# A change to a kernel

A Trainium2 kernel in Tile for eight cores. Each change is traced through the code before it is run; then its result is given, and at the end why.

## The inputs

From the reference program:

~~~python
D_MODEL = 2048
BATCH = 1
SEQ = 256
DEPTH = 1
HEAD_DIM = 128
N_HEADS = D_MODEL // HEAD_DIM
N_HEADS_SB = N_HEADS // 2
N_HEADS_DIL = N_HEADS - N_HEADS_SB
D_SB = N_HEADS_SB * HEAD_DIM
D_DIL = N_HEADS_DIL * HEAD_DIM
QKV_WIDTH = 3 * (D_SB + D_DIL)
DILATED_BRANCHES = ((128, 1), (512, 4), (2048, 16))
QUERY_BLOCK = 128
D_FF = 5504
CONV_WIDTH = 3
ROPE_THETA = 10000.0
RMS_EPS = 1e-6
kernel_name = 'hybrid_stickbreaking_dilated_convffn_layer'
_drawn_inputs = setup_float32
def setup_float32(seed: int = 0) -> dict:
    key = jax.random.key(0)
    ks = jax.random.split(key, 16)
    f32 = jnp.float32
    def gain(k, n):
        return 1.0 + 0.05 * jax.random.normal(k, (DEPTH, n), f32)
    return {
        'x': jax.random.normal(ks[0], (BATCH, SEQ, D_MODEL), f32),
        'pre_mix_gain': gain(ks[1], D_MODEL),
        'post_mix_gain': gain(ks[2], D_MODEL),
        'pre_ffn_gain': gain(ks[3], D_MODEL),
        'post_ffn_gain': gain(ks[4], D_MODEL),
        'w_in': jax.random.normal(ks[5], (DEPTH, D_MODEL, QKV_WIDTH), f32) * D_MODEL ** -0.5,
        'sb_out_gain': gain(ks[6], D_SB),
        'dil_out_gain': gain(ks[7], D_DIL),
        'w_out': jax.random.normal(ks[8], (DEPTH, D_SB + D_DIL, D_MODEL), f32) * (D_SB + D_DIL) ** -0.5,
        'w_up': jax.random.normal(ks[9], (DEPTH, D_MODEL, 2 * D_FF), f32) * D_MODEL ** -0.5,
        'conv_w': jax.random.normal(ks[10], (DEPTH, CONV_WIDTH, 2 * D_FF), f32) * CONV_WIDTH ** -0.5,
        'conv_b': 0.02 * jax.random.normal(ks[11], (DEPTH, 2 * D_FF), f32),
        'w_down': jax.random.normal(ks[12], (DEPTH, D_FF, D_MODEL), f32) * D_FF ** -0.5,
    }
def setup_float32(seed=0):
    import zlib
    import numpy as np
    out = dict(_drawn_inputs(seed))
    spreads = {}
    factors = {'conv_b': 3.435}
    for name, (base, spread) in spreads.items():
        noise = np.random.default_rng([zlib.crc32(name.encode()), seed]).standard_normal(out[name].shape)
        drawn = base * np.exp(spread * noise) if base else spread * noise
        out[name] = __import__('jax').numpy.asarray(drawn.astype(out[name].dtype))
    for name, factor in factors.items():
        out[name] = (out[name] * factor).astype(out[name].dtype)
    return out
def setup_inputs():
    return {k: jnp.asarray(v).astype(jnp.bfloat16) for k, v in setup_float32(0).items()}
~~~

## The kernel

This version passes the check below.

~~~python
import math
import numpy as np
import concourse.bass as bass
from concourse import mybir
BF = mybir.dt.bfloat16
F32 = mybir.dt.float32
I32 = mybir.dt.int32
ACT = mybir.ActivationFunctionType
ALU = mybir.AluOpType
AX = mybir.AxisListType
D = 2048
FF = 5504
FL = FF // 8
EPS = 1e-6
NEG = -1e30
CORES = ("core_a", "core_b", "hbm")
def input_shard_spec():
    return {
        "w_out": (None, None, CORES),
        "w_down": (None, None, CORES),
    }
def _bf16(a):
    import ml_dtypes
    return np.asarray(a, dtype=np.float32).astype(ml_dtypes.bfloat16)
def _constants():
    i = np.arange(128)
    kk, qq = i[:, None], i[None, :]
    def dil_count(d):
        ok = d >= 0
        return (ok & (d <= 128)).astype(int) + (ok & (d % 4 == 0)) + (ok & (d % 16 == 0))
    hi = np.zeros((2, 128, 2, 128), np.float32)
    lo = np.zeros((2, 128, 2, 128), np.float32)
    for b, d in enumerate([qq + 128 - kk, qq - kk]):
        hi[0, :, b] = np.where(d > 0, 0.0, NEG)
        c = dil_count(d)
        lg = np.where(c > 0, np.log(np.maximum(c, 1)), NEG).astype(np.float32)
        h = _bf16(lg).astype(np.float32)
        hi[1, :, b] = h
        lo[1, :, b] = np.where(c > 0, lg - h, 0.0)
    tri = np.where(kk >= qq, -1.0, 0.0)
    ones = np.ones((128, 1), np.float32)
    inv = 10000.0 ** (-np.arange(0, 128, 2, dtype=np.float32) / np.float32(128))
    ang = np.arange(256, dtype=np.float32)[None, :] * inv.astype(np.float32)[:, None]
    cos = np.concatenate([np.cos(ang), np.cos(ang)], 0)
    sin = np.concatenate([np.sin(ang), np.sin(ang)], 0)
    rot = np.zeros((128, 128), np.float32)
    for d in range(64):
        rot[d + 64, d] = -1.0
        rot[d, d + 64] = 1.0
    s = 128.0 ** -0.25
    per = []
    for t in range(2):
        sb, dl = float(t == 0), float(t == 1)
        per.append(np.concatenate([
            (cos if t else np.ones_like(cos)) * s, (sin if t else np.zeros_like(sin)) * s, rot, ones * sb, ones * dl, ones, ones,
            hi[t].reshape(128, 256), lo[t].reshape(128, 256), tri * sb,
        ], 1))
    per = np.stack([per[r // 4] for r in range(8)])
    for r in range(8):
        per[r, :, 642] = r % 2 == 0
        per[r, :, 643] = r % 2
    return _bf16(per), _bf16(np.eye(128))
def kernel(tc, ins, outs):
    nc = tc.nc
    out = outs[0]
    per_np, eye_np = _constants()
    per_d = nc.inline_tensor(per_np, name="per_core_tables")
    eye_d = nc.inline_tensor(eye_np, name="eye_table")
    WP = per_np.shape[2]
    sp, dve, act, pe, pool = nc.sync, nc.vector, nc.scalar, nc.tensor, nc.gpsimd
    from contextlib import ExitStack
    with ExitStack() as st:
        sb = st.enter_context(tc.sbuf_pool(name="sb", bufs=1))
        ps = st.enter_context(tc.psum_pool(name="ps", bufs=1))
        def T(shape, dt, name, tag=None):
            return sb.tile(shape, dt, name=name, **({"tag": tag} if tag else {}))
        def PS(shape, dt, name, bank):
            return ps.tile(shape, dt, name=name, tag=f"bank{bank}")
        HV = range(2)
        og = [T([128, 2, 8, 128], BF, f"og{h}") for h in HV]
        mg = [[T([128, 8, 128], BF, f"mg{h}{c}") for c in HV] for h in HV]
        sg1 = [T([8, 128], F32, f"sga{h}") for h in HV]
        sg2 = [T([8, 128], F32, f"sgb{h}") for h in HV]
        yg = [[T([128, 8, 256], BF, f"yg{h}{p}") for p in range(3)] for h in HV]
        fg = [T([128, 8, 256], BF, f"fg{h}") for h in HV]
        tg = [T([128, 8, 2], F32, f"tg{h}") for h in HV]
        xg = [b[:].rearrange("p i r t -> p (i r t)").rearrange("p (r c) -> p r c", r=8) for b in og]
        shared_bufs = og + mg[0] + mg[1] + sg1 + sg2 + yg[0] + yg[1] + fg + tg
        cc = st.enter_context(tc.collective(
            replica_groups=[list(range(8))], shared_outs=[b[:] for b in shared_bufs], sems=len(shared_bufs) + 6))
        sems = iter(cc.sems)
        def gather(dst, mine, rows=False):
            dst = dst[:]
            s = next(sems)
            inc = cc.remote_dma_broadcast_einops(dst, mine, remote_sem=s,
                                                 repeat="R p f -> S (R p) f" if rows else "R p f -> S p R f")
            trigger = cc.last_trigger
            cc.wait_inc(s, inc, acquire=[dst])
            return trigger
        eye = T([128, 128], BF, "eye")
        rowsA = T([40, 128], BF, "rowsA")
        act.dma_start(out=eye[:], in_=eye_d[:, :])
        act.dma_start(out=rowsA[0:16, :], in_=ins["pre_mix_gain"].rearrange("o (k p) -> (o k) p", p=128))
        act.dma_start(out=rowsA[16:32, :], in_=ins["pre_ffn_gain"].rearrange("o (k p) -> (o k) p", p=128))
        act.preload_act_table_set("natural_log_exp_and_others")
        x = ins["x"][0]
        xs = T([128, 2, 2048], BF, "xs", tag="xs")
        for c in range(4):
            sp.dma_start(out=xs[:, :, c * 512:(c + 1) * 512], in_=x.rearrange("(h p) c -> p h c", p=128)[:, :, c * 512:(c + 1) * 512])
        pid = sp.partition_id()
        c256 = pid * 256
        w_in = ins["w_in"][0].rearrange("(k p) c -> p k c", p=128)
        woff = (pid % 4) * 256 + (pid // 4) * 3072
        hoff = (pid % 4) * 256
        win = [T([128, 4, 3, 256], BF, f"win{k}", tag=f"w{k}") for k in range(4)]
        def load_win(kc, g):
            return sp.dma_start(out=win[kc][:, :, g, :], in_=w_in[:, kc * 4:kc * 4 + 4, bass.ds(woff + g * 1024, 256)])
        tab = T([128, WP], BF, "tab")
        per_r = per_d[bass.ds(pid, 1), :, :].rearrange("o p w -> (o p) w")
        for kc in range(4):
            for g in range(2):
                load_win(kc, g)
        sp.dma_start(out=tab[:, 0:644], in_=per_r[:, 0:644])
        load_win(0, 2)
        sp.dma_start(out=tab[:, 644:], in_=per_r[:, 644:])
        bulk = [load_win(kc, 2) for kc in range(1, 4)]
        for row, name, off in ((32, "post_mix_gain", c256), (34, "pre_ffn_gain", c256), (36, "sb_out_gain", hoff), (38, "dil_out_gain", hoff)):
            sp.dma_start(out=rowsA[row:row + 2, :], in_=ins[name][:, bass.ds(off, 256)].rearrange("o (k p) -> (o k) p", p=128))
        xo = T([128, 2, 256], BF, "xo")
        bulk.append(sp.dma_start(out=xo[:], in_=x.rearrange("(h p) c -> p h c", p=128)[:, :, bass.ds(c256, 256)]))
        def sync_after(i, j, why):
            tc.add_manual_dep(i.ins, j.ins.name, mybir.DependencyInfo(mybir.DependencyClass.Sync, mybir.DependencyReason.DATA), reason=why)
        def paced(depth=5, **kw):
            i = sp.dma_start(**kw)
            if len(bulk) >= depth:
                sync_after(i, bulk[-depth], "pace bulk loads")
            bulk.append(i)
            return i
        wo = T([128, 16, 256], BF, "wo", tag="xs")
        w_o = ins["w_out"][0].rearrange("(k p) c -> p k c", p=128)
        for i in range(4):
            paced(out=wo[:, i * 4:i * 4 + 4], in_=w_o[:, i * 4:i * 4 + 4])
        g3b = T([128, 256], BF, "g3b")
        sp.dma_start(out=g3b[:], in_=ins["post_ffn_gain"][:, bass.ds(c256, 256)].to_broadcast([128, 256]))
        rowsB = T([8, FL], BF, "rowsB")
        cw, cb = ins["conv_w"][0], ins["conv_b"]
        fo = pid * FL
        for g in range(2):
            o = fo + g * FF
            sp.dma_start(out=rowsB[g * 4:g * 4 + 3, :], in_=cw[:, bass.ds(o, FL)])
            sp.dma_start(out=rowsB[g * 4 + 3:g * 4 + 4, :], in_=cb[:, bass.ds(o, FL)])
        w_up = ins["w_up"][0].rearrange("(k p) c -> p k c", p=128)
        wuA = [T([128, 8, 752], BF, f"wuA{i}") for i in range(2)]
        wuB = [T([128, 8, 624], BF, f"wuB{i}") for i in range(2)]
        w_up_loads = []
        for grp in (((wuA, 0, 0, 0, 320), (wuB, 0, 1, 0, 256)), ((wuB, 256, 0, 320, 688),), ((wuA, 320, 1, 256, 688),)):
            for i in range(2):
                for dst, o, g, a, b in grp:
                    for k0 in range(0, 8, 2):
                        w_up_loads.append(paced(out=dst[i][:, k0:k0 + 2, o:o + b - a], in_=w_up[:, i * 8 + k0:i * 8 + k0 + 2, bass.ds(fo + g * FF + a, b - a)]))
        wdt = [T([128, 12, 256], BF, f"wd{i}", tag=f"w{i}") for i in range(4)]
        w_dn = ins["w_down"][0].rearrange("(r f) c -> f r c", r=8)
        tiles = [(0, 128), (128, 256), (320, 448), (448, 576), (576, 688), (256, 320)]
        for j in range(6):
            a, b = tiles[j]
            if j == 5:
                for r in range(2):
                    paced(depth=2, out=wdt[3][r * 64:r * 64 + 64, 4:8, :], in_=w_dn[a:b, r:8:2])
                break
            for r in range(0, 8, 4):
                i, e = divmod(j * 8 + r, 12)
                paced(depth=2, out=wdt[i][0:b - a, e:e + 4, :], in_=w_dn[a:b, r:r + 4])
        def wup(k, g, j):
            a, b = tiles[j]
            if j == 5:
                return wuA[k // 8][:, k % 8, 256:384]
            if g == 0:
                return wuA[k // 8][:, k % 8, a:b] if b <= 320 else wuB[k // 8][:, k % 8, a - 64:b - 64]
            return wuB[k // 8][:, k % 8, a:b] if b <= 256 else wuA[k // 8][:, k % 8, a + 64:b + 64]
        cosT, sinT, rotm, flags = tab[:, 0:256], tab[:, 256:512], tab[:, 512:640], tab[:, 640:644]
        m_hi, m_lo, tri = tab[:, 644:900], tab[:, 900:1156], tab[:, 1156:1284]
        E = mybir.EngineType
        st.enter_context(tc.manual_schedule(engines={E.PE, E.DVE, E.Activation, E.Pool}))
        warm = T([128, 512], BF, "warm")
        dve.memset(warm[:], 0.0)
        eyef = T([128, 128], F32, "eyef")
        ones256 = T([128, 256], BF, "ones256")
        pool.memset(ones256[:], 1.0)
        epsc = T([128, 1], F32, "epsc")
        pool.memset(epsc[:], EPS)
        onesm = T([128, 128], BF, "onesm")
        pool.memset(onesm[:], 1.0 / 128.0)
        ones8 = T([8, 128], F32, "ones8")
        pool.memset(ones8[:], 1.0 / D)
        usA = [T([128, 2, 130], F32, f"usA{j}") for j in range(6)]
        for j in range(6):
            pool.memset(usA[j][:, :, 0:2], 0.0)
        ys = [[T([128, 2, 128], BF, f"ys{h}{p}") for p in range(3)] for h in HV]
        for h in HV:
            pool.memset(ys[h][2][:], 0.0)
        pool.tensor_copy(eyef[:], eye[:])
        def keep_warm(n, bank):
            w = PS([128, 512], F32, "wps", bank)
            for _ in range(n):
                pe.matmul(w[:], lhsT=warm[:, 0:128], rhs=warm[:], start=True, stop=True)
        keep_warm(7, 3)
        gA = T([128, 40], F32, "gA")
        hT = T([128, 16, 256], BF, "hT", tag="hT")
        x2T = T([128, 16, 256], BF, "x2T", tag="x2T")
        sxp = T([128, 2, 4], F32, "sxp")
        junk = T([128, 512], BF, "junk")
        qk = [PS([128, 4, 128], F32, f"qk{h}", h) for h in HV]
        ptx = []
        def x2_chunk(q, kks=range(4)):
            for kk in kks:
                k = q * 4 + kk
                if q in (0, 3):
                    act.activation(x2T[:, k, :], ptx[q][:, kk, :], ACT.Copy, scale=gA[:, 16 + k:17 + k])
                else:
                    dve.tensor_scalar(out=x2T[:, k, :], in0=ptx[q][:, kk, :], scalar1=gA[:, 16 + k:17 + k], scalar2=None, op0=ALU.mult)
        for q in range(4):
            ptx.append(PS([128, 4, 256], BF, f"ptx{q}", 4 + q))
            for h in HV:
                for kk in range(4):
                    k = q * 4 + kk
                    pe.transpose(ptx[q][:, kk, h * 128:(h + 1) * 128], xs[:, h, k * 128:(k + 1) * 128], eye[:])
            if q == 0:
                pt = PS([128, 32], BF, "ptA", 2)
                pe.transpose(pt[:], rowsA[0:32, :], eye[0:32, 0:32])
                dve.tensor_copy(gA[:, 0:32], pt[:])
            for h in HV:
                act.activation(junk[:], xs[:, h, q * 512:(q + 1) * 512], ACT.Square, accum_out=sxp[:, h, q:q + 1])
            for kk in range(4):
                k = q * 4 + kk
                dve.tensor_scalar(out=hT[:, k, :], in0=ptx[q][:, kk, :], scalar1=gA[:, k:k + 1], scalar2=None, op0=ALU.mult)
        x2_chunk(0)
        def qk_mm(h, ks, gs=(0, 1)):
            for k in ks:
                for n in range(4):
                    i, g = divmod(n, 2)
                    if g not in gs:
                        continue
                    pe.matmul(qk[h][:, n, :], lhsT=win[k // 4][:, k % 4, g, i * 128:(i + 1) * 128], rhs=hT[:, k, h * 128:(h + 1) * 128],
                              start=(k == 0 and n == 0), stop=(k == 15 and n == 3))
        def v_mm(h, ks):
            for k in ks:
                pe.matmul(vp[h][:], lhsT=hT[:, k, h * 128:(h + 1) * 128], rhs=win[k // 4][:, k % 4, 2, :],
                          start=(k == 0), stop=(k == 15))
        sx = T([128, 2], F32, "sx")
        dve.reduce_sum(out=sx[:], in_=sxp[:], axis=AX.X)
        def rsqrt_mean(dst, src, tmp):
            act.activation(tmp, src, ACT.Ln, scale=1.0 / D, bias=epsc[:])
            return act.activation(dst, tmp, ACT.Exp, scale=-0.5)
        sxb = T([128, 256], F32, "sxb")
        r0b = T([128, 256], BF, "r0b")
        cosr = T([128, 256], BF, "cosr")
        sinr = T([128, 256], BF, "sinr")
        f32t = T([128, 256], F32, "f32t")
        keep_warm(3, 3)
        qk_mm(0, range(0, 4))
        qk_mm(1, range(0, 2))
        qk_mm(0, range(4, 8))
        spx = PS([128, 256], F32, "spx", 3)
        for h in HV:
            pe.matmul(spx[:, h * 128:(h + 1) * 128], lhsT=sx[:, h:h + 1].to_broadcast([128, 128]), rhs=eyef[:], start=True, stop=True)
        rsqrt_mean(r0b[:], spx[:], f32t[:])
        r0 = T([128, 2], F32, "r0")
        r0t = T([128, 2], F32, "r0t")
        qk_mm(0, range(8, 12))
        x2_chunk(1)
        x2_chunk(2)
        for g in range(2):
            qk_mm(0, range(12, 16), (g,))
        def each(name, shape, dt, tag=None):
            return [T(shape, dt, f"{name}{h}", tag=tag and f"{tag}{h}") for h in HV]
        q0, t1, t2 = each("q0_", [128, 4, 128], BF, "gl"), each("t1_", [128, 4, 128], BF, "ta"), each("t2_", [128, 4, 128], BF, "tb")
        qr = [T([128, 4, 128], BF, f"qr{h}") for h in HV]
        za, spl, P = ([T([128, 2, 1 + h, 128], dt, f"{n}{h}", tag=f"{n}{h}") for h in HV] for n, dt in (("za", F32), ("spl", BF), ("P", BF)))
        mx, dg, sq = each("mx", [128, 2], F32), each("dgm", [128, 2, 128], BF), each("sq", [128, 2, 2, 128], BF, "sq")
        d2, oT, vs = each("d2_", [128, 2, 128], F32), each("oT", [128, 2, 128], BF), each("vs", [128, 256], BF)
        TS = [slice(h * 128, (h + 1) * 128) for h in HV]
        isf = T([128, 4], F32, "isf")
        nall, ndil, dones, sones = (T([128, 128], BF, n) for n in ("nall", "ndil", "dones", "sones"))
        def bc(ap, n, at=1):
            shape = list(ap.shape)
            shape.insert(at, n)
            return ap.unsqueeze(at).to_broadcast(shape)
        def rope_a(h):
            act.activation(q0[h][:], qk[h][:], ACT.Copy)
            dve.tensor_tensor(out=t1[h][:], in0=q0[h][:], in1=bc(cosr[:, TS[h]], 4), op=ALU.mult)
        def rope_b(h, bank):
            rp = PS([128, 4, 128], F32, f"rp{h}", bank)
            pe.matmul(rp[:], lhsT=rotm, rhs=q0[h][:], start=True, stop=True)
            dve.tensor_tensor(out=t2[h][:], in0=rp[:], in1=bc(sinr[:, TS[h]], 4), op=ALU.mult)
            dve.tensor_tensor(out=qr[h][:], in0=t1[h][:], in1=t2[h][:], op=ALU.add)
        def scores(name, h, masks, bank):
            t = PS([128, 2, 1 + h, 128], F32, f"{name}{h}", bank)
            a = 0 if h else 128
            for n, m in enumerate(masks):
                pe.matmul(t[:].rearrange("p i b q -> p i (b q)"), lhsT=eye[:], rhs=bc(m[:, a:256], 2), start=(n == 0), stop=False)
            for i in HV:
                for b in range(1 + h):
                    pe.matmul(t[:, i, b, :], lhsT=qr[b][:, 2 * i + 1, :], rhs=qr[h][:, 2 * i, :], start=False, stop=(len(masks) == 1 and i == 1 and b == h))
            return t
        def sp_a(h, z):
            act.activation(za[h][:], z[:], ACT.Abs)
            act.activation(za[h][:], za[h][:], ACT.Exp, scale=-1.0)
        def sp_ln(h):
            act.activation(za[h][:], za[h][:], ACT.Ln, bias=1.0)
        def sp_b(h, z):
            dve.scalar_tensor_tensor(out=spl[h][:], in0=z[:], scalar=0.0, in1=za[h][:], op0=ALU.max, op1=ALU.add)
        def row_max(h, bank):
            t = PS([128, 2, 128 * (1 + h)], F32, f"zq{h}", bank)
            for b in range(1 + h):
                m = m_hi[:, 0:128] if b < h else m_hi[:, 128:256]
                pe.matmul(t[:, :, b * 128:(b + 1) * 128], lhsT=m, rhs=bc(eye[:], 2), start=(b == 0), stop=False)
            for i in HV:
                for b in range(1 + h):
                    pe.matmul(t[:, i, b * 128:(b + 1) * 128], lhsT=qr[h][:, 2 * i, :], rhs=qr[b][:, 2 * i + 1, :], start=False, stop=(i == 1 and b == h))
            return t
        def max_dg(h, t):
            dve.reduce_max(out=mx[h][:], in_=t[:], axis=AX.X)
            for i in HV:
                dve.tensor_scalar(out=dg[h][:, i, :], in0=eye[:], scalar1=mx[h][:, i:i + 1], scalar2=None, op0=ALU.mult)
        def probs(h, z2):
            pe.matmul(z2[:], lhsT=ndil[:], rhs=bc(dg[h][:], 1 + h, 2), start=False, stop=False)
            if h:
                pe.matmul(z2[:, :, 0, :], lhsT=nall[:], rhs=spl[h][:, :, 1, :], start=False, stop=False)
            pe.matmul(z2[:], lhsT=tri, rhs=spl[h][:], start=False, stop=True)
            act.activation(P[h][:], z2[:], ACT.Exp)
        def heads_a(h, bank, bank2):
            den = PS([128, 2, 128], F32, f"den{h}", bank2)
            pe.matmul(den[:], lhsT=sones[:], rhs=ones256[:], start=True, stop=False)
            for b in range(1 + h):
                pe.matmul(den[:], lhsT=dones[:], rhs=P[h][:, :, b, :], start=False, stop=(b == h))
            act.activation(sq[h][:, 1], den[:], ACT.Square, scale=math.sqrt(EPS))
            n = PS([128, 2, 128], F32, f"nd{h}", bank)
            for i in HV:
                for b in range(1 + h):
                    pe.matmul(n[:, i, :], lhsT=vs[b][:, i * 128:(i + 1) * 128], rhs=P[h][:, i, b, :], start=(b == 0), stop=(b == h))
            act.activation(sq[h][:, 0], n[:], ACT.Square)
            return n
        def heads_b(h, n, bank):
            ss = PS([128, 2, 128], F32, f"ss{h}", bank)
            for a in (1, 0):
                pe.matmul(ss[:], lhsT=onesm[:], rhs=sq[h][:, a], start=(a == 1), stop=(a == 0))
            act.activation(d2[h][:], ss[:], ACT.Ln)
            return act.activation(d2[h][:], d2[h][:], ACT.Exp, scale=-0.5)
        def heads_c(h, n):
            for i in HV:
                last = dve.scalar_tensor_tensor(out=oT[h][:, i, :], in0=n[:, i, :], scalar=hg[:, i:i + 1], in1=d2[h][:, i, :], op0=ALU.mult, op1=ALU.mult)
                gather(og[h][:, i], oT[h][:, i])
            if h:
                sync_after(w_up_loads[26], last, "keep the queue short for the head exchange")
        dve.tensor_tensor(out=cosr[:], in0=r0b[:], in1=cosT, op=ALU.mult)
        dve.tensor_tensor(out=sinr[:], in0=r0b[:], in1=sinT, op=ALU.mult)
        pool.tensor_copy(isf[:], flags)
        for t, src, col, m in ((nall, ones256, 0, -1.0), (ndil, ones256, 1, -1.0), (dones, ones256, 1, 1.0), (sones, onesm, 0, 1.0)):
            pool.tensor_scalar(out=t[:], in0=src[:, 0:128], scalar1=isf[:, col:col + 1], scalar2=m, op0=ALU.mult, op1=ALU.mult)
        rope_a(0)
        act.activation(sxb[:], spx[:], ACT.Copy)
        rsqrt_mean(r0[:], sx[:], r0t[:])
        x2_chunk(3, range(2))
        qk_mm(1, range(2, 4))
        rope_b(0, 4)
        vp = [PS([128, 256], F32, "vp0", 2)]
        v_mm(0, range(0, 8))
        zA = scores("z", 0, (m_hi,), 5)
        sp_a(0, zA)
        sp_ln(0)
        zqA = row_max(0, 6)
        max_dg(0, zqA)
        sp_b(0, zA)
        yA = scores("y", 0, (m_hi, m_lo), 3)
        v_mm(0, range(8, 16))
        act.activation(vs[0][:], vp[0][:], ACT.Copy, scale=r0[:, 0:1])
        probs(0, yA)
        hg = T([128, 2], F32, "hg")
        gg = T([128, 2], F32, "gg")
        ptb = PS([128, 8], BF, "ptb", 5)
        pe.transpose(ptb[:], rowsA[32:40, :], eye[32:40, 32:40])
        dve.tensor_copy(gA[:, 32:40], ptb[:])
        dve.tensor_scalar(out=hg[:], in0=gA[:, 36:38], scalar1=isf[:, 0:1], scalar2=None, op0=ALU.mult)
        dve.scalar_tensor_tensor(out=hg[:], in0=gA[:, 38:40], scalar=isf[:, 1:2], in1=hg[:], op0=ALU.mult, op1=ALU.add)
        dve.tensor_tensor(out=gg[:], in0=gA[:, 32:34], in1=gA[:, 34:36], op=ALU.mult)
        qk_mm(1, range(4, 5))
        nA = heads_a(0, 0, 6)
        qk_mm(1, range(5, 7))
        heads_b(0, nA, 4)
        heads_c(0, nA)
        x2_chunk(3, range(2, 4))
        qk_mm(1, range(7, 16))
        rope_a(1)
        vp.append(PS([128, 256], F32, "vp1", 3))
        v_mm(1, range(0, 8))
        rope_b(1, 5)
        xoT = T([128, 2, 256], BF, "xoT")
        def own_x(bank):
            pxo = PS([128, 2, 256], BF, "pxo", bank)
            for c in range(2):
                for h in HV:
                    pe.transpose(pxo[:, c, TS[h]], xo[:, h, c * 128:(c + 1) * 128], eye[:])
            act.activation(xoT[:], pxo[:], ACT.Copy)
        ms, sqm, m1, x1w, sqx = (each(n, [128, 2, 128], BF) for n in ("ms", "sqm", "m1", "x1w", "sqx"))
        st1, st2r = each("st1", [1, 128], F32), each("st2r", [1, 128], F32)
        def out_proj(h, banks):
            mp = [PS([128, 128], F32, f"mp{h}{c}", banks[c]) for c in range(2)]
            for i in range(2):
                for c in range(2):
                    for r in range(8):
                        pe.matmul(mp[c][:], lhsT=wo[:, 2 * r + i, c * 128:(c + 1) * 128], rhs=og[h][:, i, r, :],
                                  start=(i == 0 and r == 0), stop=(i == 1 and r == 7))
            scale = [lambda c=c: dve.tensor_scalar(out=ms[h][:, c], in0=mp[c][:], scalar1=gg[:, c:c + 1], scalar2=None, op0=ALU.mult) for c in range(2)]
            scale[0]()
            act.activation(sqm[h][:, 0], mp[0][:], ACT.Square)
            last = act.activation(sqm[h][:, 1], mp[1][:], ACT.Square)
            if h == 0:
                sync_after(w_up_loads[11], last, "keep the queue short for the mix exchange")
            scale[1]()
            return mp
        def mix_send(h, mp, bank):
            s1 = PS([1, 128], F32, f"s1_{h}", bank)
            for c in range(2):
                pe.matmul(s1[:], lhsT=ones256[:, 0:1], rhs=sqm[h][:, c], start=(c == 0), stop=(c == 1))
            act.activation(st1[h][:], s1[:], ACT.Copy)
            gather(mg[h][0], ms[h][:, 0])
            gather(sg1[h], st1[h][:], rows=True)
            for c in range(2):
                act.activation(m1[h][:, c], mp[c][:], ACT.Copy, scale=gA[:, 32 + c:33 + c])
            gather(mg[h][1], ms[h][:, 1])
        def cross_a(h):
            dve.tensor_tensor(out=m1[h][:], in0=m1[h][:], in1=bc(r1w[h][:], 2), op=ALU.mult)
            dve.tensor_tensor(out=x1w[h][:], in0=m1[h][:], in1=xoT[:, :, TS[h]], op=ALU.add)
            act.activation(sqx[h][:], x1w[h][:], ACT.Square)
        def cross_b(h, bank):
            s2 = PS([1, 128], F32, f"s2_{h}", bank)
            for c in range(2):
                pe.matmul(s2[:], lhsT=ones256[:, 0:1], rhs=sqx[h][:, c], start=(c == 0), stop=(c == 1))
            act.activation(st2r[h][:], s2[:], ACT.Copy)
            gather(sg2[h], st2r[h][:], rows=True)
        r1w = each("r1w", [128, 128], BF)
        r2s = each("r2s", [128, 128], F32)
        r1t, r2t = (each(n, [128, 128], F32, "rt") for n in ("r1t", "r2t"))
        def rsqrt(dst, mean, tmp):
            act.activation(tmp, mean, ACT.Ln, bias=epsc[:])
            return act.activation(dst, tmp, ACT.Exp, scale=-0.5)
        x1T = T([128, 2, 2, 8, 128], BF, "x1T", tag="hT")
        KORD = [*range(0, 16, 2), *range(1, 16, 2)]
        def mix_norm(h, bank):
            p = PS([128, 128], F32, f"sm{h}", bank)
            pe.matmul(p[:], lhsT=ones8[:], rhs=sg1[h][:], start=True, stop=True)
            rsqrt(r1w[h][:], p[:], r1t[h][:])
        def x1_chunk(h, q):
            a, b = ((0, 2), (2, 5), (5, 8), (8, 12), (12, 16))[q]
            c, a, b = a // 8, a % 8, (b - 1) % 8 + 1
            dst = x1T[:, h, c, a:b, :]
            dve.tensor_tensor(out=dst, in0=mg[h][c][:, a:b, :], in1=bc(r1w[h][:], b - a), op=ALU.mult)
            dve.tensor_tensor(out=dst, in0=dst, in1=x2T[:, 2 * a + c:2 * b + c - 1:2, TS[h]], op=ALU.add)
        def x1_norm(h, bank):
            p = PS([128, 128], F32, f"sn{h}", bank)
            pe.matmul(p[:], lhsT=ones8[:], rhs=sg2[h][:], start=True, stop=True)
            return rsqrt(r2s[h][:], p[:], r2t[h][:])
        x1o = T([128, 2, 256], BF, "x1o")
        def residual(bank):
            mn = PS([128, 2, 256], BF, "mn", bank)
            for h in HV:
                for c in range(2):
                    pe.transpose(mn[:, h, TS[c]], x1w[h][:, c], eye[:])
            act.activation(x1o[:], mn[:], ACT.Copy)
            for h in HV:
                gather(xg[h], x1o[:, h])
        gB = T([128, 48], F32, "gB")
        def conv_params(bank):
            ptc = PS([128, 7, 8], BF, "ptc", bank)
            for j, (a, b) in enumerate(tiles[:5] + [(256, 384), (192, 320)]):
                pe.transpose(ptc[0:b - a, j, :], rowsB[:, a:b], eye[0:8, 0:8])
            return ptc
        def conv_params_copy(ptc):
            dve.tensor_copy(gB[:, 0:32], ptc[:, 0:4, :].rearrange("p j s -> p (j s)"))
            dve.tensor_copy(gB[0:112, 32:40], ptc[0:112, 4, :])
            dve.tensor_copy(gB[0:64, 40:44], ptc[0:64, 5, 0:4])
            dve.tensor_copy(gB[64:128, 40:44], ptc[64:128, 6, 4:8])
        class Tile:
            def __init__(self, j, h, bank, acc):
                self.j, self.h, self.bank, self.tag = j, h, bank, acc
                self.n = tiles[j][1] - tiles[j][0] if j < 5 else 128
                self.G = 1 if j == 5 else 2
                self.u = None
            def mm(self, ks=range(16), gs=(0, 1)):
                if self.u is None:
                    self.u = PS([128, 2, 128], F32, f"u{self.j}{self.h}", self.bank)
                    self.first = True
                for k in (KORD[i] for i in ks):
                    for g in gs[:self.G]:
                        pe.matmul(self.u[0:self.n, g, :], lhsT=wup(k, g, self.j), rhs=x1T[:, self.h, k % 2, k // 2, :],
                                  start=self.first, stop=(k == 15 and g == self.G - 1))
                        self.first = False
            def conv_a(self):
                self.conv_us()
                self.conv_ids()
            def conv_us(self):
                n, G, j, h = self.n, self.G, self.j, self.h
                self.us = us = usA[j] if h == 0 else T([128, 2, 130], F32, f"usB{j}", tag=("za1", "spl1", "sq1")[j % 3])
                if h:
                    pool.tensor_copy(us[0:n, 0:G, 0:2], usA[j][0:n, 0:G, 128:130])
                dve.tensor_tensor(out=us[0:n, 0:G, 2:130], in0=self.u[0:n, 0:G, :], in1=bc(r2s[h][0:n, :], G), op=ALU.mult)
            def conv_ids(self):
                n, G, j, h, us = self.n, self.G, self.j, self.h, self.us
                self.acc = T([128, 2, 128], F32, f"acc{j}{h}", tag=self.tag)
                for g in range(G):
                    col = j * 8 + g * 4
                    act.activation(self.acc[0:n, g], us[0:n, g, 2:130], ACT.Identity, scale=gB[0:n, col + 2:col + 3], bias=gB[0:n, col + 3:col + 4])
            def tap(self, g, tap):
                n, col = self.n, self.j * 8 + g * 4 + tap
                dve.scalar_tensor_tensor(out=self.acc[0:n, g], in0=self.us[0:n, g, tap:tap + 128], scalar=gB[0:n, col:col + 1], in1=self.acc[0:n, g], op0=ALU.mult, op1=ALU.add)
            def conv_m(self):
                n, col = self.n, self.j * 8 + 4
                if self.G == 2:
                    self.t = T([128, 128], F32, f"tap{self.j}{self.h}", tag=("za0", "P1")[self.j % 2])
                    act.activation(self.t[0:n], self.us[0:n, 1, 0:128], ACT.Copy, scale=gB[0:n, col:col + 1])
            def conv_t(self):
                n = self.n
                for g in range(self.G):
                    self.tap(g, 1)
                    if g == 0:
                        self.tap(g, 0)
                if self.G == 2:
                    pool.tensor_tensor(out=self.acc[0:n, 1], in0=self.acc[0:n, 1], in1=self.t[0:n], op=ALU.add)
            def gelu(self):
                self.gl = T([128, 128], F32, f"gel{self.j}{self.h}", tag=f"gl{self.j % 2}")
                if self.j < 5:
                    return act.activation(self.gl[0:self.n], self.acc[0:self.n, 0], ACT.Gelu_apprx_tanh)
                return act.activation(self.gl[64:128], self.acc[0:64, 0], ACT.Gelu_apprx_tanh)
            def send(self):
                j, n, y = self.j, self.n, ys[self.h][self.j // 2]
                if j < 5:
                    pool.tensor_tensor(out=y[0:n, j % 2], in0=self.gl[0:n], in1=self.acc[0:n, 1], op=ALU.mult)
                else:
                    for p in range(2):
                        dve.scalar_tensor_tensor(out=y[p * 64:p * 64 + 64, 1], in0=self.gl[64:128], scalar=isf[64:128, 2 + p:3 + p], in1=self.acc[64:128, 0], op0=ALU.mult, op1=ALU.mult)
                if j % 2:
                    gather(yg[self.h][j // 2], y[:].rearrange("p a t -> p (a t)"))
        def down(h, f, cols, j):
            if j == 5:
                for m in range(4):
                    pe.matmul(f, lhsT=yc[h][:, m, :], rhs=wdt[3][:, 4 + m, cols], start=False, stop=(m == 3))
                return
            n = tiles[j][1] - tiles[j][0]
            for r in range(8):
                pe.matmul(f, lhsT=yg[h][j // 2][0:n, r, TS[j % 2]], rhs=wdt[(j * 8 + r) // 12][0:n, (j * 8 + r) % 12, cols],
                          start=(j == 0 and r == 0), stop=False)
        yc = [T([128, 4, 128], BF, f"yc{h}", ("gl0", "gl1")[h]) for h in HV]
        def join(h):
            dve.tensor_tensor(out=yc[h][:], in0=yg[h][2][:, 0:8:2, TS[1]], in1=yg[h][2][:, 1:8:2, TS[1]], op=ALU.add)
        mp = out_proj(0, (0, 2))
        mix_send(0, mp, 6)
        zB = scores("z", 1, (m_hi,), 7)
        sp_a(1, zB)
        zqB = row_max(1, 4)
        max_dg(1, zqB)
        v_mm(1, range(8, 12))
        mix_norm(0, 1)
        sp_ln(1)
        ptc = conv_params(5)
        v_mm(1, range(12, 16))
        act.activation(vs[1][:], vp[1][:], ACT.Copy, scale=r0[:, 1:2])
        yB = scores("y", 1, (m_hi, m_lo), 6)
        own_x(4)
        x1_chunk(0, 0)
        x1_chunk(0, 1)
        sp_b(1, zB)
        x1_chunk(0, 2)
        TAGS = ("ta0", "tb0", "ta1", "tb1")
        A = [Tile(j, 0, (0, 2, 4, 5, 6, 0)[j], TAGS[(0, 1, 2, 3, 0, 1)[j]]) for j in range(6)]
        B = [Tile(j, 1, (1, 3, 2, 4, 5, 6)[j], TAGS[(2, 3, 0, 1, 2, 3)[j]]) for j in range(6)]
        def mm01(*ks):
            for t in A[0:2]:
                t.mm(range(*ks))
        mm01(0, 5)
        probs(1, yB)
        x1_chunk(0, 3)
        x1_chunk(0, 4)
        mm01(5, 8)
        nB = heads_a(1, 1, 6)
        cross_a(0)
        conv_params_copy(ptc)
        mm01(8, 10)
        heads_b(1, nB, 3)
        mm01(10, 12)
        cross_b(0, 7)
        heads_c(1, nB)
        mm01(12, 16)
        A[2].mm(gs=(0,))
        A[3].mm(range(8), gs=(0,))
        x1_norm(0, 7)
        A[3].mm(range(8, 16), gs=(0,))
        A[0].conv_a()
        A[0].conv_m()
        A[1].conv_us()
        mp = out_proj(1, (1, 3))
        A[4].mm(range(5), gs=(0,))
        mix_send(1, mp, 7)
        A[0].conv_t()
        A[4].mm(range(5, 16), gs=(0,))
        A[1].conv_ids()
        A[1].conv_m()
        A[1].conv_t()
        A[2].mm(gs=(1,))
        A[2].conv_us()
        mix_norm(1, 1)
        cross_a(1)
        for q in range(5):
            x1_chunk(1, q)
        A[3].mm(gs=(1,))
        A[4].mm(gs=(1,))
        cross_b(1, 7)
        A[2].conv_ids()
        A[2].conv_m()
        A[5].mm()
        A[3].conv_us()
        A[2].conv_t()
        B[0].mm(range(8))
        last = x1_norm(1, 7)
        with tc.issue_after(last.ins):
            act.preload_act_table_set("gelu_apprx_tanh_and_others")
        B[0].mm(range(8, 16))
        for t in A[0:2]:
            t.gelu()
            t.send()
        A[3].conv_ids()
        A[2].gelu()
        seq = A[2:] + B
        for n, t in enumerate(seq):
            nx = seq[n + 1] if n + 1 < len(seq) else None
            if nx in B[1:]:
                nx.mm()
            early = n < 7
            if n:
                if early:
                    nx.conv_us()
                t.conv_m()
                t.conv_t()
                if early:
                    nx.conv_ids()
                last = t.gelu()
                seq[n - 1].send()
            if n == 2:
                residual(7)
            if nx and not early:
                nx.conv_a()
        with tc.issue_after(last.ins):
            act.preload_act_table_set("natural_log_exp_and_others")
        seq[-1].send()
        st2 = [T([128, 2], F32, f"st2{h}") for h in HV]
        for h in HV:
            dve.memset(st2[h][:], 0.0)
        fs = [T([128, 256], BF, f"fs{h}") for h in HV]
        s2 = T([128, 2], F32, "s2")
        r3 = T([128, 2], F32, "r3")
        r3t = T([128, 2], F32, "r3t")
        fin = T([128, 2, 2048], BF, "fin", tag="hT")
        dg3 = T([128, 128], BF, "dg3")
        for h in HV:
            join(h)
        pieces = [[slice(0, 256)], TS]
        for h in HV:
            for a, cols in enumerate(pieces[h]):
                w = cols.stop - cols.start
                f = PS([128, w], F32, f"fp{h}{a}", 1 + h + a)
                for j in range(6):
                    down(h, f[:], cols, j)
                act.activation(junk[:, 0:w], f[:], ACT.Square, scale=D ** -0.5, accum_out=st2[h][:, a:a + 1])
                if a == len(pieces[h]) - 1:
                    gather(tg[h], st2[h][:])
                dve.tensor_tensor(out=fs[h][:, cols], in0=f[:], in1=g3b[:, cols], op=ALU.mult)
                gather(fg[h][:, :, cols], fs[h][:, cols])
            dve.reduce_sum(out=s2[:, h:h + 1], in_=tg[h][:].rearrange("p r s -> p (r s)"), axis=AX.X)
            rsqrt(r3[:, h:h + 1], s2[:, h:h + 1], r3t[:, h:h + 1])
            def piece(a, b):
                return [t.rearrange("p r c -> p (r c)")[:, a:b] for t in (
                    fin[:, h].rearrange("p (r c) -> p r c", c=256), xg[h], fg[h][:])]
            def store(a, b):
                sp.dma_start(out=out[0, h * 128:(h + 1) * 128, a:b], in_=fin[:, h, a:b])
            def scaled(eng, a, b):
                o, x1, f = piece(a, b)
                if eng is act:
                    act.activation(o, f, ACT.Copy, scale=r3[:, h:h + 1])
                else:
                    eng.tensor_scalar(out=o, in0=f, scalar1=r3[:, h:h + 1], scalar2=None, op0=ALU.mult)
            def plus_x1(eng, a, b):
                o, x1, f = piece(a, b)
                eng.tensor_tensor(out=o, in0=o, in1=x1, op=ALU.add)
            if h == 0:
                scaled(act, 1280, 1536)
                scaled(act, 1536, 2048)
                scaled(act, 1024, 1280)
                scaled(dve, 0, 512)
                plus_x1(dve, 0, 512)
                plus_x1(pool, 1280, 1536)
                scaled(dve, 512, 1024)
                plus_x1(dve, 512, 1024)
                plus_x1(dve, 1536, 2048)
                plus_x1(dve, 1024, 1280)
                store(0, 1024)
                store(1024, 2048)
                continue
            dve.tensor_scalar(out=dg3[:], in0=eye[:], scalar1=r3[:, h:h + 1], scalar2=None, op0=ALU.mult)
            acc = [PS([128, 512], F32, f"acc_out{n}", 4 + n) for n in range(2)]
            for n in range(2):
                pe.matmul(acc[n][:], lhsT=eye[:], rhs=piece(1024 + n * 512, 1536 + n * 512)[1], start=True, stop=False)
            for n in range(2):
                a, b = 1024 + n * 512, 1536 + n * 512
                pe.matmul(acc[n][:], lhsT=dg3[:], rhs=piece(a, b)[2], start=False, stop=True)
                act.activation(piece(a, b)[0], acc[n][:], ACT.Copy)
            scaled(dve, 0, 512)
            plus_x1(dve, 0, 512)
            store(0, 512)
            scaled(pool, 768, 1024)
            plus_x1(pool, 768, 1024)
            store(1024, 1536)
            scaled(dve, 512, 768)
            plus_x1(dve, 512, 768)
            store(512, 1024)
            act.dma_start(out=out[0, h * 128:(h + 1) * 128, 1536:2048], in_=fin[:, h, 1536:2048])
~~~

## The check

Each version is built for the chip and then run in the instruction-level simulator with its race detector on. The run must end, and the outputs must be finite and agree with the reference within bounds. A version can fail by a data race, a semaphore race, a deadlock, NaN or inf, wrong values, a read of memory that it has not written, or a refusal by the build. The simulator fills memory that was never written with NaN and refuses most reads of bytes that still belong to an earlier tile. Tile gives a tile its slot at its first write; tiles of one tag take their slots in the order in which the code first writes them, while other ready work may be reordered; a deadlock over slots is found when the kernel is built. The race detector takes semaphore waits and drains, with what follows from them, as order. Queue order serves between TensorE's matmuls and transposes, except in the row-tile case below; on another engine it does not order a compute instruction's write after an earlier compute instruction's read, whatever the distance. It also counts as data races, when nothing orders them, two engines on one PSUM bank and 32-partition quadrant, reads included; two matmuls from different row tiles of one tiling mode into one bank and quadrant; and two Pool instructions in which different Q7 cores both read or both write the same 16 partitions, the cores being counted from each operand's start partition. A wait on an engine's compute instruction covers its earlier compute instructions. Most reads of SBUF or PSUM bytes last written under another tensor's name are refused, padding included.

## Change 1, to the kernel above

~~~diff
--- before.py
+++ after.py
@@ -502,7 +502,7 @@
                 n, G, j, h = self.n, self.G, self.j, self.h
                 self.us = us = usA[j] if h == 0 else T([128, 2, 130], F32, f"usB{j}", tag=("za1", "spl1", "sq1")[j % 3])
                 if h:
-                    pool.tensor_copy(us[0:n, 0:G, 0:2], usA[j][0:n, 0:G, 128:130])
+                    dve.tensor_copy(us[0:n, 0:G, 0:2], usA[j][0:n, 0:G, 128:130])
                 dve.tensor_tensor(out=us[0:n, 0:G, 2:130], in0=self.u[0:n, 0:G, :], in1=bc(r2s[h][0:n, :], G), op=ALU.mult)
             def conv_ids(self):
                 n, G, j, h, us = self.n, self.G, self.j, self.h, self.us
@@ -565,7 +565,6 @@
         v_mm(1, range(12, 16))
         act.activation(vs[1][:], vp[1][:], ACT.Copy, scale=r0[:, 1:2])
         yB = scores("y", 1, (m_hi, m_lo), 6)
-        own_x(4)
         x1_chunk(0, 0)
         x1_chunk(0, 1)
         sp_b(1, zB)
@@ -576,7 +575,9 @@
         def mm01(*ks):
             for t in A[0:2]:
                 t.mm(range(*ks))
-        mm01(0, 5)
+        mm01(0, 2)
+        own_x(4)
+        mm01(2, 5)
         probs(1, yB)
         x1_chunk(0, 3)
         x1_chunk(0, 4)
@@ -608,16 +609,18 @@
         A[2].mm(gs=(1,))
         A[2].conv_us()
         mix_norm(1, 1)
+        A[3].mm(gs=(1,))
         cross_a(1)
         for q in range(5):
             x1_chunk(1, q)
-        A[3].mm(gs=(1,))
+            if q == 3:
+                A[3].conv_us()
         A[4].mm(gs=(1,))
         cross_b(1, 7)
         A[2].conv_ids()
         A[2].conv_m()
         A[5].mm()
-        A[3].conv_us()
+        A[3].conv_ids()
         A[2].conv_t()
         B[0].mm(range(8))
         last = x1_norm(1, 7)
@@ -627,27 +630,25 @@
         for t in A[0:2]:
             t.gelu()
             t.send()
-        A[3].conv_ids()
         A[2].gelu()
         seq = A[2:] + B
         for n, t in enumerate(seq):
             nx = seq[n + 1] if n + 1 < len(seq) else None
             if nx in B[1:]:
                 nx.mm()
-            early = n < 7
             if n:
-                if early:
+                if nx:
                     nx.conv_us()
+                else:
+                    join(0)
                 t.conv_m()
                 t.conv_t()
-                if early:
+                if nx:
                     nx.conv_ids()
                 last = t.gelu()
                 seq[n - 1].send()
             if n == 2:
                 residual(7)
-            if nx and not early:
-                nx.conv_a()
         with tc.issue_after(last.ins):
             act.preload_act_table_set("natural_log_exp_and_others")
         seq[-1].send()
@@ -660,65 +661,66 @@
         r3t = T([128, 2], F32, "r3t")
         fin = T([128, 2, 2048], BF, "fin", tag="hT")
         dg3 = T([128, 128], BF, "dg3")
-        for h in HV:
-            join(h)
-        pieces = [[slice(0, 256)], TS]
-        for h in HV:
-            for a, cols in enumerate(pieces[h]):
-                w = cols.stop - cols.start
-                f = PS([128, w], F32, f"fp{h}{a}", 1 + h + a)
-                for j in range(6):
-                    down(h, f[:], cols, j)
-                act.activation(junk[:, 0:w], f[:], ACT.Square, scale=D ** -0.5, accum_out=st2[h][:, a:a + 1])
-                if a == len(pieces[h]) - 1:
-                    gather(tg[h], st2[h][:])
-                dve.tensor_tensor(out=fs[h][:, cols], in0=f[:], in1=g3b[:, cols], op=ALU.mult)
-                gather(fg[h][:, :, cols], fs[h][:, cols])
+        def down_piece(h, a, cols, bank):
+            w = cols.stop - cols.start
+            f = PS([128, w], F32, f"fp{h}{a}", bank)
+            for j in range(6):
+                down(h, f[:], cols, j)
+            act.activation(junk[:, 0:w], f[:], ACT.Square, scale=D ** -0.5, accum_out=st2[h][:, a:a + 1])
+            if cols.stop == 256:
+                gather(tg[h], st2[h][:])
+            dve.tensor_tensor(out=fs[h][:, cols], in0=f[:], in1=g3b[:, cols], op=ALU.mult)
+            gather(fg[h][:, :, cols], fs[h][:, cols])
+        def norm(h):
             dve.reduce_sum(out=s2[:, h:h + 1], in_=tg[h][:].rearrange("p r s -> p (r s)"), axis=AX.X)
             rsqrt(r3[:, h:h + 1], s2[:, h:h + 1], r3t[:, h:h + 1])
-            def piece(a, b):
-                return [t.rearrange("p r c -> p (r c)")[:, a:b] for t in (
-                    fin[:, h].rearrange("p (r c) -> p r c", c=256), xg[h], fg[h][:])]
-            def store(a, b):
-                sp.dma_start(out=out[0, h * 128:(h + 1) * 128, a:b], in_=fin[:, h, a:b])
-            def scaled(eng, a, b):
-                o, x1, f = piece(a, b)
-                if eng is act:
-                    act.activation(o, f, ACT.Copy, scale=r3[:, h:h + 1])
-                else:
-                    eng.tensor_scalar(out=o, in0=f, scalar1=r3[:, h:h + 1], scalar2=None, op0=ALU.mult)
-            def plus_x1(eng, a, b):
-                o, x1, f = piece(a, b)
-                eng.tensor_tensor(out=o, in0=o, in1=x1, op=ALU.add)
-            if h == 0:
-                scaled(act, 1280, 1536)
-                scaled(act, 1536, 2048)
-                scaled(act, 1024, 1280)
-                scaled(dve, 0, 512)
-                plus_x1(dve, 0, 512)
-                plus_x1(pool, 1280, 1536)
-                scaled(dve, 512, 1024)
-                plus_x1(dve, 512, 1024)
-                plus_x1(dve, 1536, 2048)
-                plus_x1(dve, 1024, 1280)
-                store(0, 1024)
-                store(1024, 2048)
-                continue
-            dve.tensor_scalar(out=dg3[:], in0=eye[:], scalar1=r3[:, h:h + 1], scalar2=None, op0=ALU.mult)
-            acc = [PS([128, 512], F32, f"acc_out{n}", 4 + n) for n in range(2)]
-            for n in range(2):
-                pe.matmul(acc[n][:], lhsT=eye[:], rhs=piece(1024 + n * 512, 1536 + n * 512)[1], start=True, stop=False)
-            for n in range(2):
-                a, b = 1024 + n * 512, 1536 + n * 512
-                pe.matmul(acc[n][:], lhsT=dg3[:], rhs=piece(a, b)[2], start=False, stop=True)
-                act.activation(piece(a, b)[0], acc[n][:], ACT.Copy)
-            scaled(dve, 0, 512)
-            plus_x1(dve, 0, 512)
-            store(0, 512)
-            scaled(pool, 768, 1024)
-            plus_x1(pool, 768, 1024)
-            store(1024, 1536)
-            scaled(dve, 512, 768)
-            plus_x1(dve, 512, 768)
-            store(512, 1024)
-            act.dma_start(out=out[0, h * 128:(h + 1) * 128, 1536:2048], in_=fin[:, h, 1536:2048])
+        def piece(h, a, b):
+            return [t.rearrange("p r c -> p (r c)")[:, a:b] for t in (
+                fin[:, h].rearrange("p (r c) -> p r c", c=256), xg[h], fg[h][:])]
+        def store(eng, h, a, b):
+            eng.dma_start(out=out[0, h * 128:(h + 1) * 128, a:b], in_=fin[:, h, a:b])
+        def scaled(eng, h, a, b):
+            o, x1, f = piece(h, a, b)
+            if eng is act:
+                act.activation(o, f, ACT.Copy, scale=r3[:, h:h + 1])
+            else:
+                eng.tensor_scalar(out=o, in0=f, scalar1=r3[:, h:h + 1], scalar2=None, op0=ALU.mult)
+        def plus_x1(eng, h, a, b):
+            o, x1, f = piece(h, a, b)
+            eng.tensor_tensor(out=o, in0=o, in1=x1, op=ALU.add)
+        down_piece(0, 0, slice(0, 256), 1)
+        join(1)
+        down_piece(1, 0, TS[0], 2)
+        norm(0)
+        scaled(act, 0, 1280, 1536)
+        scaled(act, 0, 1536, 2048)
+        scaled(dve, 0, 0, 512)
+        plus_x1(dve, 0, 0, 512)
+        scaled(dve, 0, 512, 1024)
+        down_piece(1, 1, TS[1], 3)
+        plus_x1(pool, 0, 1280, 1536)
+        plus_x1(dve, 0, 512, 1024)
+        store(sp, 0, 0, 1024)
+        scaled(act, 0, 1024, 1280)
+        plus_x1(dve, 0, 1536, 2048)
+        plus_x1(dve, 0, 1024, 1280)
+        store(sp, 0, 1024, 2048)
+        acc = [PS([128, 512], F32, f"acc_out{n}", 4 + n) for n in range(2)]
+        for n in range(2):
+            pe.matmul(acc[n][:], lhsT=eye[:], rhs=piece(1, 1024 + n * 512, 1536 + n * 512)[1], start=True, stop=False)
+        norm(1)
+        dve.tensor_scalar(out=dg3[:], in0=eye[:], scalar1=r3[:, 1:2], scalar2=None, op0=ALU.mult)
+        for n in range(2):
+            o, x1, f = piece(1, 1024 + n * 512, 1536 + n * 512)
+            pe.matmul(acc[n][:], lhsT=dg3[:], rhs=f, start=False, stop=True)
+            act.activation(o, acc[n][:], ACT.Copy)
+        scaled(dve, 1, 0, 512)
+        plus_x1(dve, 1, 0, 512)
+        store(sp, 1, 0, 512)
+        scaled(pool, 1, 768, 1024)
+        plus_x1(pool, 1, 768, 1024)
+        store(sp, 1, 1024, 1536)
+        scaled(dve, 1, 512, 768)
+        plus_x1(dve, 1, 512, 768)
+        store(sp, 1, 512, 1024)
+        store(act, 1, 1536, 2048)
~~~

### Trace

1. The hunks, in order.
- `conv_us`: the two-column halo copy for h=1 moves from Pool to VectorE. It touches `usB{j}` (tags za1, spl1, sq1) and `usA[j]`.
- `own_x(4)` moves behind the first two k-steps of `mm01`. It touches bank 4, `xo` and `xoT`.
- `A[3].mm(gs=(1,))` moves before `cross_a(1)`, `A[3].conv_us()` goes in after `x1_chunk(1, 3)`, and `A[3].conv_ids()` moves before the gelu phase. They touch bank 5, `usA[3]` and tag tb1.
- Tile loop: `conv_us`/`conv_ids` now run ahead on every trip with an `nx`, and `join(0)` runs at n=9. This touches tags gl0 and ta/tb and the us tags.
- Tail: functions replace the loop over h, and the two halves interleave. It touches banks 1–5, `st2`, `tg`, `fg`, `fin` and the stores.

2. Halo copy. `dve.tensor_copy(us[0:n, 0:G, 0:2], usA[j][0:n, 0:G, 128:130])` has fp32 SBUF operands, both starting at partition 0, so VectorE may run it. Columns 128:130 of `usA[j]` come from `A[j].conv_us` on the same engine. The Trainium skill's VectorE page says the DRAIN does not make a same-engine read-after-write safe, so a semaphore must order it. Tile generates one from the tile access, and here many instructions also lie between. The next op writes 2:130, disjoint columns. For j=5, G=1 and only g=0 is copied, which is also all that `tap` reads. For j=4, n=112 on both sides. Closed.

3. Do the us slots come free? `usB0` takes za1, last read by `sp_b(1, zB)`. `usB1` takes spl1, last read by `probs(1, yB)`. `usB2` takes sq1, last read in `heads_b(1, ...)`. All of these are much earlier. `usB3` at n=6 needs the reads of `usB0` at n=4. `usB4` at n=7 needs those of `usB1` at n=5. `usB5` at n=8 needs those of `usB2` at n=6. Each last read precedes the new first write on every engine concerned, so no cycle forms.

4. `own_x(4)`. Bank 4 is written in the order `zqB`, `pxo`, `A[2].u`, as before. `mm01(0, 2)` takes KORD entries 0 and 2, which are `x1T[:, 0, 0, 0]` and `[..1]`, both written by `x1_chunk(0, 0)`. `mm01(2, 5)` takes r=2..4, from `x1_chunk(0, 1)`. Could the ScalarE copy to `xoT`, now waiting behind these matmuls, block something they need? The matmuls need `r1w[0]`, from `mix_norm(0, 1)`, which ScalarE runs earlier, and VectorE's `x1_chunk`. Neither follows the copy on ScalarE. `probs(1, yB)` needs `spl[1]`, from VectorE and the earlier `sp_ln(1)`. The reader of `xoT`, `cross_a(0)`, is still later. Banks 0 and 2 were freed by the `mp` reads in `out_proj(0)` and `mix_send(0)`. Closed.

5. `A[3].mm(gs=(1,))`. Its weights are `wuA[:, k, 512:640]` (448+64), from loads 24–31. Load 26 waits for `last` of `heads_c(1, nB)`, which VectorE issues long before. `A[3]` has finished g=0 over all 16 k, so `first` is False. The opening matmul cleared the bank's written bits and g=1 uses other columns: the first write overwrites, later ones add. Stop falls on k=15, g=1.

6. `A[3].conv_us()` on VectorE waits for that PE work. On PE only `mix_norm(1, 1)` newly stands in front of it, and it needs `sg1[1]` from all cores. Each core sends that from `mix_send(1, ...)`, before any of this. Bank 1, for `mix_norm`, needs the reads of `mp[0]`, which are earlier too. `x1_chunk(1, 4)` then follows with no dependence back. `r2s[0]` came from `x1_norm(0, 7)`. No cycle.

7. `A[3].conv_ids()` writes an acc in tb1, formerly `t2[1]`, last read in `rope_b(1, 5)`. Its bias and scale in `gB` were filled by `conv_params_copy(ptc)`. It is an Identity ACTIVATE before the gelu table load, like `A[2].conv_ids()`, and the skill lists cheap functions as filler in every set. Closed.

8. Loop by hand, seq = A2, A3, A4, A5, B0..B5.
- n=0: nothing inside `if n`. A3's us and acc already exist.
- n=1: A4.conv_us, A3's conv, A4.conv_ids in ta0 (A0 has been sent), A3.gelu, A2.send.
- n=4: B1.mm, B1.conv_us, B0's conv, B1's acc in tb1 (A3 was sent at n=2), B0.gelu, A5.send, which sends `yg[0][2]`.
- n=7: B4's acc in ta1 needs B0.send, done at n=5.
- n=8: B5.mm in bank 6 (A4.u was read at n=1). B5's acc in tb1 needs B1.send, done at n=6. Then B4.gelu into gl0 and B3.send.
- n=9: `join(0)`, B5.conv_t, B5.gelu into gl1 (B3's gel was sent at n=8), B4.send.
Every tile gets conv_us and conv_ids exactly once: A0..A3 outside, A4..B5 at n=1..8.

9. Suspicion at n=9: `yc[0]` has tag gl0, and `join(0)` writes it before the code reaches B4.send, which still reads `gel41` in gl0. Is that a slot deadlock or an overwrite? The slot order gel41 (n=8), then `yc[0]`, is the code's order. VectorE's `join(0)` must wait for the release of gel41, hence for B4.send. j=4 makes that `pool.tensor_tensor(... in0=self.gl[0:n], in1=self.acc[0:n, 1])`, on Pool. Its inputs are B4.gelu (ScalarE, n=8) and the acc, with VectorE's taps and Pool's add at n=8. At n=9 Pool has nothing in front of it: B5 has G=1, so B5.conv_t issues no Pool add, and there is no Pool halo copy any more. Earlier Pool work (B3.send, B4's add) needs only n≤8. So B4.send never waits for VectorE past `join(0)`, and the release arrives. The release covers gel41's readers, so there is no overwrite.

10. `join(0)` reads `yg[0][2]`, gathered at n=4 from every core. No core's A5.send depends on another's `join`, so no cross-core cycle. `join(1)` takes gl1 after `seq[-1].send()` and reads `yg[1][2]`, whose gather was issued by then.

11. Down pieces. `down_piece(0, 0, slice(0, 256), 1)`, `(1, 0, TS[0], 2)` and `(1, 1, TS[1], 3)` take banks 1, 2 and 3 as 1+h+a did. Their former users B0.u, B2.u and B1.u have been read. `cols.stop == 256` is true for the first and third pieces only, so `tg[0]` goes out once, and `tg[1]` after both columns of `st2[1]`. The third piece writes `fs[1]` columns 128:256, disjoint from the first send's source.

12. Semaphores: gathers are og 4, mg 4, sg1 2, sg2 2, yg 6, xg 2, tg 2, fg 3 = 25. The pool has 20 + 6 = 26, and no semaphore is reused.

13. Cross-core order in the tail: `norm(0)` waits for `tg[0]` from all cores, sent before any core's `norm(0)`. The scaled pieces read `fg[0]`, also sent earlier. The second h=1 piece behind them on ScalarE waits for no peer that waits for it. `norm(1)` follows the send of `tg[1]`.

14. Output columns. h=0: 0–512 and 512–1024 VectorE; 1024–1280 ScalarE then VectorE; 1280–1536 ScalarE then Pool; 1536–2048 ScalarE then VectorE. Each is scaled once, then added once, before its store. h=1: 0–512 and 512–768 VectorE, 768–1024 Pool, 1024–2048 through `acc`. Four stores cover 0–2048. `fin` takes hT after B5.mm, the last reader of `x1T`.

15. `acc` uses banks 4 and 5, freed by B3.u and B4.u. The eye matmul starts each group and the `dg3` matmul ends it, with no other group in those banks between. `dg3` uses `r3[:, 1:2]`, written by `norm(1)` just before. Pool touches only SBUF.

16. Weighing: no fault was found. The riskiest new access is `join(0)` writing gl0 ahead of B4.send. It closes because that send is a Pool instruction fed only by n=8 work. What remains is doubt about the builder's handling of that inverted slot order. The version is expected to pass.

Verdict before the run: it passes the check (chance of passing: 84 in 100).

### Result

The version passed the check.

## Why change 1 passed

A near version read memory that it had not written, or went out of bounds:

~~~text
concourse.bass_interp.WorkerFailure: Worker process crashed during simulation: 1 (exit code 1), 2 (exit code 1), 4 (exit code 1), 5 (exit code 1), 6 (exit code 1), 8 (exit code 1)
Worker 1 raised RuntimeError: Attempt to read data for psum tensor u30_893 (id: 38) accessed memory that's potentially conflicting with
- rp1_625 (line 78, id: 21)
(The other workers' errors are in this exception's `raised`, and on stderr.)
~~~

From that version to this one:

~~~diff
--- before.py
+++ after.py
@@ -610,4 +610,5 @@
         A[2].conv_us()
         mix_norm(1, 1)
+        A[3].mm(gs=(1,))
         cross_a(1)
         for q in range(5):
@@ -615,5 +616,4 @@
             if q == 3:
                 A[3].conv_us()
-        A[3].mm(gs=(1,))
         A[4].mm(gs=(1,))
         cross_b(1, 7)
~~~

The place that could most easily have broken is the early `A[3].conv_us()` inside the `x1_chunk(1, q)` loop. It reads `self.u[0:n, 0:G, :]` with G=2, so it reads both the g=0 and g=1 columns of `u30`. Earlier calls write only `gs=(0,)`; `A[3].mm(gs=(1,))` writes the rest. This version puts that call directly after `mix_norm(1, 1)`, before the loop, so both halves are written before the read.

The near version put `A[3].mm(gs=(1,))` after the loop. At q=3 VectorE then read bytes 512 to 1023 of bank 5 per partition, which `u30` had not yet written. Their last writer was `rp1`, a [128, 4, 128] fp32 tile filling the 2 KiB bank in `rope_b(1, 5)`. `ptc`, between them in bank 5, is [128, 7, 8] bf16 and covers only 112 bytes. The message names exactly this pair, `u30_893` against `rp1_625`. The rule, that bytes last written under another tensor's name are refused, comes from the check. Tile orders a read after writes already traced; a write placed later in the code cannot be its source. On a chip the same order would likely feed old rotary products into the convolution (not run).

The trace in hindsight. The forecast was right. Steps 5 and 6 decided it: g=1 is written by `A[3].mm(gs=(1,))`, and `A[3].conv_us()` "waits for that PE work". They did not name `rp1` as the bytes' earlier owner. Step 6 is false in "On PE only `mix_norm(1, 1)` newly stands in front of it": `mix_norm(1, 1)` already preceded `A[3].mm(gs=(1,))`, and `cross_a(1)` and `x1_chunk` hold no matmul, so the PE order there is unchanged. Step 1's "on every trip with an `nx`" is too wide: at n=0 there is an `nx`, but both calls stand under `if n:`, as step 8 has it. The counts of 25 gathers and 26 semaphores recount correctly. The pass settles the doubt in steps 9 and 16: Tile accepted `join(0)` writing gl0 ahead of `B[4]`'s send in the code, for this build.

To carry over. When a read of a PSUM tile is moved earlier and the tile is filled by several calls over different columns, check that every column it reads is written before it in the code, and which tile owned that bank before.
